# Expert phase: a separate piece order and matmul schedule for the down projection of groups that hold a single tile

A Trainium2 kernel in raw Bass, reviewed for correctness before it was run.

## The reference

~~~python
import jax, jax.numpy as jnp
from jax import lax
import numpy as np
D_MODEL = 1024
BATCH = 1
SEQ = 2048
DEPTH = 1
MIX_WIDTH = D_MODEL
GLA_HEADS = 4
GLA_DV = (MIX_WIDTH // 2) // GLA_HEADS
GLA_DK = GLA_DV // 2
GLA_GATE_RANK = 16
GLA_GATE_NORM = 16.0
GLA_CHUNK = 16
RET_HEADS = 4
RET_DK = (MIX_WIDTH // 2) // RET_HEADS
RET_DV = RET_DK
RET_CHUNK = 128
ROPE_BASE = 10000.0
N_EXPERTS = 32
TOP_K = 4
D_EXPERT = D_MODEL
SWIGLU_LIMIT = 7.0
SWIGLU_ALPHA = 1.702
EPS = 1e-6
GLA_QK = GLA_HEADS * GLA_DK
GLA_VW = GLA_HEADS * GLA_DV
RET_QK = RET_HEADS * RET_DK
RET_VW = RET_HEADS * RET_DV
MIX_IN = 2 * GLA_QK + 2 * GLA_VW + GLA_GATE_RANK + 2 * RET_QK + 2 * RET_VW
kernel_name = 'hymba_gla_retnet_moe_adaln'
def rmsnorm(x, w):
    xf = x.astype(jnp.float32)
    y = xf * lax.rsqrt(jnp.mean(xf * xf, axis=-1, keepdims=True) + EPS)
    return (y * w.astype(jnp.float32)).astype(x.dtype)
def layernorm_nobias(x, w):
    xf = x.astype(jnp.float32)
    mu = jnp.mean(xf, axis=-1, keepdims=True)
    var = jnp.mean(jnp.square(xf - mu), axis=-1, keepdims=True)
    return ((xf - mu) * lax.rsqrt(var + EPS) * w.astype(jnp.float32))
def rotary(x, positions):
    half = x.shape[-1] // 2
    inv = ROPE_BASE ** (-jnp.arange(half, dtype=jnp.float32) / half)
    ang = positions.astype(jnp.float32)[..., None] * inv
    cos = jnp.cos(ang)[:, :, None, :]
    sin = jnp.sin(ang)[:, :, None, :]
    x1, x2 = x[..., :half].astype(jnp.float32), x[..., half:].astype(jnp.float32)
    return jnp.concatenate([x1 * cos - x2 * sin, x1 * sin + x2 * cos], axis=-1).astype(x.dtype)
def chunk_state_scan(decay, U):
    def step(S, inp):
        d, u = inp
        return d * S + u, S
    _, prev = lax.scan(step, jnp.zeros_like(U[0]), (decay, U))
    return prev
def gla_chunked(q, k, v, log_a):
    B, S, H, dk = q.shape
    dv = v.shape[-1]
    C = GLA_CHUNK
    N = S // C
    q = q.reshape(B, N, C, H, dk)
    k = k.reshape(B, N, C, H, dk)
    v = v.reshape(B, N, C, H, dv)
    b = jnp.cumsum(log_a.astype(jnp.float32).reshape(B, N, C, H, dk), axis=2)
    causal = jnp.tril(jnp.ones((C, C), dtype=bool))[:, :, None, None]
    diff = b[:, :, :, None] - b[:, :, None, :]
    decay = jnp.exp(jnp.where(causal, diff, -jnp.inf))
    A = jnp.einsum('bntshd,bnshd->bnhts', decay * q[:, :, :, None], k)
    o_intra = jnp.einsum('bnhts,bnshv->bnthv', A, v)
    b_last = b[:, :, -1]
    k_up = k * jnp.exp(b_last[:, :, None] - b)
    U = jnp.einsum('bnshd,bnshv->nbhdv', k_up, v).astype(jnp.float32)
    chunk_decay = jnp.exp(b_last).transpose(1, 0, 2, 3)[..., None]
    S_prev = chunk_state_scan(chunk_decay, U)
    o_inter = jnp.einsum('bnthd,nbhdv->bnthv', q * jnp.exp(b), S_prev)
    return (o_intra + o_inter).reshape(B, S, H, dv)
def retention_chunked(q, k, v, log_gamma):
    B, S, H, dk = q.shape
    dv = v.shape[-1]
    C = RET_CHUNK
    N = S // C
    q = q.reshape(B, N, C, H, dk)
    k = k.reshape(B, N, C, H, dk)
    v = v.reshape(B, N, C, H, dv)
    idx = jnp.arange(C, dtype=jnp.float32)
    rel = idx[:, None] - idx[None, :]
    Dmask = jnp.where((rel >= 0)[None], jnp.exp(rel[None] * log_gamma[:, None, None]), 0.0)
    scores = jnp.einsum('bnthd,bnshd->bnhts', q, k) * Dmask
    o_intra = jnp.einsum('bnhts,bnshv->bnthv', scores, v)
    xi = jnp.exp((idx + 1.0)[:, None] * log_gamma[None, :])
    zeta = jnp.exp((C - 1.0 - idx)[:, None] * log_gamma[None, :])
    U = jnp.einsum('bnshd,bnshv->nbhdv', k * zeta[None, None, :, :, None], v).astype(jnp.float32)
    chunk_decay = jnp.broadcast_to(jnp.exp(C * log_gamma)[None, None, :, None, None], (N, 1, H, 1, 1))
    R_prev = chunk_state_scan(chunk_decay, U)
    o_inter = jnp.einsum('bnthd,nbhdv->bnthv', q * xi[None, None, :, :, None], R_prev)
    return (o_intra + o_inter).reshape(B, S, H, dv)
def hybrid_mixer(h, positions, w_in, w_gk2, b_gk, gla_onorm, ret_onorm, w_out):
    B, S, _ = h.shape
    sizes = [GLA_QK, GLA_QK, GLA_VW, GLA_VW, GLA_GATE_RANK, RET_QK, RET_QK, RET_VW, RET_VW]
    cuts = np.cumsum(sizes)[:-1].tolist()
    proj = h @ w_in
    gq, gk, gv, gg, glr, rq, rk, rv, rg = jnp.split(proj, cuts, axis=-1)
    gq = gq.reshape(B, S, GLA_HEADS, GLA_DK) * (GLA_DK ** -0.5)
    gk = gk.reshape(B, S, GLA_HEADS, GLA_DK)
    gv = gv.reshape(B, S, GLA_HEADS, GLA_DV)
    log_a = jax.nn.log_sigmoid((glr @ w_gk2 + b_gk).astype(jnp.float32)) / GLA_GATE_NORM
    log_a = log_a.reshape(B, S, GLA_HEADS, GLA_DK)
    o_gla = gla_chunked(gq, gk, gv, log_a)
    o_gla = rmsnorm(o_gla.astype(jnp.float32), gla_onorm) * jax.nn.silu(gg.reshape(B, S, GLA_HEADS, GLA_DV).astype(jnp.float32))
    log_gamma = jnp.log(1.0 - jnp.exp2(-5.0 - jnp.arange(RET_HEADS, dtype=jnp.float32)))
    rq = rotary(rq.reshape(B, S, RET_HEADS, RET_DK), positions)
    rk = rotary(rk.reshape(B, S, RET_HEADS, RET_DK), positions) * (RET_DK ** -0.5)
    rv = rv.reshape(B, S, RET_HEADS, RET_DV)
    o_ret = retention_chunked(rq, rk, rv, log_gamma)
    o_ret = layernorm_nobias(o_ret, ret_onorm) * jax.nn.silu(rg.reshape(B, S, RET_HEADS, RET_DV).astype(jnp.float32))
    o = jnp.concatenate([o_gla.reshape(B, S, GLA_VW), o_ret.reshape(B, S, RET_VW)], axis=-1).astype(h.dtype)
    return o @ w_out
def moe_ffn(h, w_router, b_router, w_gu, b_gu, w_down, b_down):
    B, S, D = h.shape
    T = B * S
    hf = h.reshape(T, D)
    logits = (hf @ w_router + b_router).astype(jnp.float32)
    top_val, top_idx = lax.top_k(logits, TOP_K)
    weights = jax.nn.softmax(top_val, axis=-1).astype(h.dtype)
    flat_e = top_idx.reshape(-1)
    order = jnp.argsort(flat_e)
    sorted_e = flat_e[order]
    tok = order // TOP_K
    group_sizes = jnp.bincount(flat_e, length=N_EXPERTS).astype(jnp.int32)
    xs = hf[tok]
    gu = lax.ragged_dot(xs, w_gu, group_sizes) + b_gu[sorted_e]
    gate, up = jnp.split(gu, 2, axis=-1)
    gate = jnp.minimum(gate, SWIGLU_LIMIT)
    up = jnp.clip(up, -SWIGLU_LIMIT, SWIGLU_LIMIT)
    act = (up + 1.0) * (gate * jax.nn.sigmoid(SWIGLU_ALPHA * gate))
    out = lax.ragged_dot(act.astype(h.dtype), w_down, group_sizes) + b_down[sorted_e]
    out = out * weights.reshape(-1)[order][:, None]
    y = jnp.zeros((T, D), dtype=out.dtype).at[tok].add(out)
    return y.reshape(B, S, D).astype(h.dtype)
def setup_inputs(seed: int = 0) -> dict:
    key = jax.random.key(seed)
    ks = jax.random.split(key, 24)
    f32 = jnp.float32
    L, D, E, F = DEPTH, D_MODEL, N_EXPERTS, D_EXPERT
    nrm = lambda k, shape, fan: jax.random.normal(k, shape, f32) * (fan ** -0.5)
    x = jax.random.normal(ks[0], (BATCH, SEQ, D), f32)
    c = jax.random.normal(ks[1], (BATCH, D), f32)
    positions = (jnp.arange(SEQ, dtype=jnp.int32)[None, :]
                 + jax.random.randint(ks[2], (BATCH, 1), 0, 1024, dtype=jnp.int32))
    return {
        'x': x,
        'c': c,
        'positions': positions,
        'w_ada': nrm(ks[3], (L, D, 6 * D), D),
        'b_ada': 0.02 * jax.random.normal(ks[4], (L, 6 * D), f32),
        'norm1': 1.0 + 0.05 * jax.random.normal(ks[5], (L, D), f32),
        'w_in': nrm(ks[6], (L, D, MIX_IN), D),
        'w_gk2': nrm(ks[7], (L, GLA_GATE_RANK, GLA_QK), GLA_GATE_RANK),
        'b_gk': 0.1 * jax.random.normal(ks[8], (L, GLA_QK), f32),
        'gla_onorm': 1.0 + 0.05 * jax.random.normal(ks[9], (L, GLA_DV), f32),
        'ret_onorm': 1.0 + 0.05 * jax.random.normal(ks[10], (L, RET_DV), f32),
        'w_out': nrm(ks[11], (L, MIX_WIDTH, D), MIX_WIDTH),
        'norm2': 1.0 + 0.05 * jax.random.normal(ks[12], (L, D), f32),
        'w_router': nrm(ks[13], (L, D, E), D),
        'b_router': 0.01 * jax.random.normal(ks[14], (L, E), f32),
        'w_gu': nrm(ks[15], (L, E, D, 2 * F), D),
        'b_gu': 0.02 * jax.random.normal(ks[16], (L, E, 2 * F), f32),
        'w_down': nrm(ks[17], (L, E, F, D), F),
        'b_down': 0.02 * jax.random.normal(ks[18], (L, E, D), f32),
        'norm_f': 1.0 + 0.05 * jax.random.normal(ks[19], (D,), f32),
    }
def reference(x, c, positions, w_ada, b_ada, norm1, w_in, w_gk2, b_gk, gla_onorm, ret_onorm,
              w_out, norm2, w_router, b_router, w_gu, b_gu, w_down, b_down, norm_f):
    for l in range(DEPTH):
        mod = jax.nn.silu(c) @ w_ada[l] + b_ada[l]
        sh1, sc1, g1, sh2, sc2, g2 = jnp.split(mod[:, None, :], 6, axis=-1)
        h = rmsnorm(x, norm1[l]) * (1.0 + sc1) + sh1
        x = x + g1 * hybrid_mixer(h, positions, w_in[l], w_gk2[l], b_gk[l],
                                  gla_onorm[l], ret_onorm[l], w_out[l])
        h = rmsnorm(x, norm2[l]) * (1.0 + sc2) + sh2
        x = x + g2 * moe_ffn(h, w_router[l], b_router[l], w_gu[l], b_gu[l], w_down[l], b_down[l])
    return rmsnorm(x, norm_f)
_drawn_inputs = setup_inputs
def setup_inputs(seed=0):
    import zlib
    import numpy as np
    out = dict(_drawn_inputs(seed))
    spreads = {}
    factors = {'b_router': 2.673, 'b_gu': 6.905, 'b_down': 8.0}
    for name, (base, spread) in spreads.items():
        noise = np.random.default_rng([zlib.crc32(name.encode()), seed]).standard_normal(out[name].shape)
        drawn = base * np.exp(spread * noise) if base else spread * noise
        out[name] = __import__('jax').numpy.asarray(drawn.astype(out[name].dtype))
    for name, factor in factors.items():
        out[name] = (out[name] * factor).astype(out[name].dtype)
    return out
~~~

## The kernel before

This version passed the check below.

Parts that the change does not touch are left out, as marked.

~~~python
from contextlib import ExitStack
import numpy as np
import concourse.bass as bass
from concourse import mybir
P = 128
F32 = mybir.dt.float32
F32R = mybir.dt.float32r
I32 = mybir.dt.int32
ALU = mybir.AluOpType
ACT = mybir.ActivationFunctionType
AX_X = mybir.AxisListType.X
D = 1024
S = 2048
NT = S // P
KD = D // P
N = 512
EPS = 1e-6
GH, GDK, GDV, RANK = 4, 64, 128, 16
RH, RDK = 4, 128
GATE_NORM = 16.0
SUB = 32
ROPE_BASE = 10000.0
PROJ = 3584
NC_IN = PROJ // N
GLR = 1536
C_GQ, C_GK, C_GV, C_GG = 0, 256, 512, 1024
C_RQ, C_RK, C_RV, C_RG = 1536, 2048, 2560, 3072
E = 32
TOPK = 4
GT = 3
HALF, HR = GT, P // 2
SLOTS = GT + 1
HALF_BIT = 4
ROWS = S + P
PLACES = E * NT
NG = (S * TOPK - E) // (GT * P) + E
PIECES = 4
SK = KD // PIECES
RAW = 2 * PIECES
FIELDS = 7
LIMIT = 7.0
SIG = 1.702
def w_in_column(chunk):
    return chunk * N + (RANK if chunk * N >= GLR else 0)
class Kit:
    def __init__(self, nc, ctx, phase):
        self.nc, self.ctx, self.phase, self.signals = nc, ctx, phase, []
    def sb(self, name, shape, dt=F32):
        return self.ctx.enter_context(self.nc.sbuf_tensor(f"{self.phase}_{name}", shape, dt))
    def ps(self, name, shape):
        return self.ctx.enter_context(self.nc.psum_tensor(f"{self.phase}_bank_{name}", shape, F32))
    def sem(self, name):
        self.signals.append(self.nc.alloc_semaphore(f"{self.phase}_{name}"))
# ... lines 54 to 128 left out
CONST_AT = constants()[1]
CONST_SHARED = CONST_AT["inv_freq"][0]
GAMMA_TILE = [float(np.exp(P * np.log(1.0 - 2.0 ** (-5.0 - h)))) for h in range(RH)]
def modulation_programs(nc, k, A, keep):
    FIRST, ORDER = 4, (0, 2, 1, 3)
    HK = KD // 2
# ... lines 135 to 262 left out
def projection_programs(nc, k, A, keep):
    HT = NT // 2
    CHUNKS, QUARTERS = 2 * NC_IN, 4
    QROWS = KD // QUARTERS
    raw = keep["w_raw"]
    hhi, hlo = (k.sb(n, [P, KD, HT, P], F32R) for n in ("h_hi", "h_lo"))
    MODS, PIECES = 4, 2
# ... lines 270 to 289 left out
    HALF = RDK // 2
# ... lines 291 to 296 left out
    TWO_PI = 2 * np.pi
# ... lines 298 to 300 left out
    MAGIC = 12582912.0
# ... lines 302 to 305 left out
    C_SILU, C_Q, C_K, C_V = (C_GG // N, C_RG // N), C_RQ // N, C_RK // N, C_RV // N
    C_POST = (C_Q, C_K, C_V)
# ... lines 308 to 621 left out
    def tensor(pe):
# ... lines 623 to 633 left out
        for half in range(2):
            for c in range(NC_IN):
# ... lines 636 to 638 left out
                for i in range(HT):
# ... lines 640 to 644 left out
                    for s in range(KD):
                        if g == 0 and i == 0 and s % QROWS == 0:
                            pe.wait_ge(wlo_done, s // QROWS + 1)
                        if g == 0 and i == 0 and s == KD // 2:
                            pe.wait_ge(lo_done, 6)
                        if g == 0 and i == 0 and s == KD - 2:
                            transposes(0, 1)
# ... lines 652 to 662 left out
                    if i == 0 and c - 2 in range(MODS):
                        pe.wait_ge(piece_used, (half * MODS + c - 1) * KD)
                        pe.wait_ge(mod_ready, half * MODS + c - 1)
                        nc.tensor.matmul(mod_ps[:], keep["const"]("ones"), mod_sum[:], start=True,
                                         stop=True).then_inc(mod_full, 1)
                for b in range(2 if c == 0 else 0):
                    pe.wait_ge(rlo_done, half + 1)
# ... lines 670 to 708 left out
def phase_mixer(nc, k, A, keep):
    FROM = CONST_AT["sum_to"][0]
    own_const = k.sb("const", [P, sum(w for _, w in CONST_AT.values()) - FROM])
    PAIR = GH // 2
    NSUB = P // SUB
    kcols = [SUB * (i + 1) for i in range(NSUB)]
    kfrom = [sum(kcols[:i]) for i in range(NSUB)]
    KW = sum(kcols)
    MOST_EXP = float(np.exp(80.0))
    GV, GG, RK, RV, RG = (n * N for n in range(5))
# ... lines 719 to 736 left out
    R = k.sb("ret_state", [P, RH, RDK])
# ... lines 738 to 757 left out
    with nc.Block() as block:
        @block.sync
        def _(sp):
# ... lines 761 to 794 left out
            for s, n in ((0, "gla_onorm"), (1, "ret_onorm")):
                sp.dma_start(o_norm[:, s:s + 1], A[n].rearrange("o d -> d o"),
                             allow_slow_non_contiguous=True).then_inc(w_out_in, 16)
            for n in range(2):
                for c in range(2):
# ... lines 800 to 815 left out
        def _(pool):
# ... lines 817 to 831 left out
            def gate_weights(u, j):
# ... lines 833 to 835 left out
                c = j >> 2 if isinstance(j, int) else (j >> 2).with_bounds(min_val=0, max_val=1)
                nc.gpsimd.tensor_tensor(at, at, g1[:, bass.ds(c, 1)], ALU.mult).then_inc(w_gated, 1)
            def step(i, u, j):
                if has(i, 1):
# ... lines 840 to 929 left out
        def _(dve):
# ... lines 931 to 1023 left out
            def out_weights_lo(t, u, j):
                dve.wait_ge(w_hi_done, t + 1)
                at = bass.ds(j, 1)
                nc.vector.scalar_tensor_tensor(out=w_lo[:, u, at], in0=w_out[:, u, at], scalar=o_norm[:, u:u + 1],
                                               in1=w_hi[:, u, at], op0=ALU.mult, op1=ALU.subtract).then_inc(w_lo_done, 1)
            log_decay(0)
            differences(0)
# ... lines 1031 to 1037 left out
        def _(pe):
# ... lines 1039 to 1041 left out
            def gate_logits(t):
                pe.wait_ge(ev["glr"], t + 3)
                pe.wait_ge(ev["bs"], t + 2)
                nc.tensor.matmul(b_z[:, 0:2 * P], glr[:], wgk[:], start=True, stop=True).then_inc(ev["z"], 1)
            def running_sums(t):
                pe.wait_ge(ev["la"], t + 3)
# ... lines 1048 to 1050 left out
                nc.tensor.matmul(b_run[:, 2 * P:4 * P], const("sum_after"), la[:], start=True,
                                 stop=True).then_inc(ev["run"], 1)
            def gla_turn(t, u, j):
                pe.wait_ge(early_in[u], (j + 1) * 32)
# ... lines 1055 to 1122 left out
def routing_programs(nc, k, A, keep):
# ... lines 1124 to 1174 left out
    NOWHERE = 3.0e38
    def sync(sp):
# ... lines 1177 to 1207 left out
        for n in range(RAW):
            sp.dma_start(raw[:, n], expert_piece(A, 0, n)).then_inc(first_in, 16)
        for t in range(NT - 4, NT):
            store_y(t, t % 2)
# ... lines 1212 to 1234 left out
    def scalar(act):
        act.sem_inc(h2_out, 16)
        load_ln_exp(nc)
        def first_weights_hi(n):
            act.wait_ge(first_in, RAW * 16)
            nc.scalar.copy(first[:, 0, n * SK:(n + 1) * SK], raw[:, n]).then_inc(first_hi, 1)
        def split_hi(t, u):
            act.wait_ge(ev["t1"], t + 3)
# ... lines 1243 to 1284 left out
    def vector(dve):
# ... lines 1286 to 1289 left out
        SETUP, BEFORE, PER = own.n + 1, 15, 25
# ... lines 1291 to 1298 left out
        def first_weights_lo(n, done=first_lo):
            dve.wait_ge(first_hi, n + 1)
            rows = slice(n * SK, (n + 1) * SK)
            nc.vector.tensor_tensor(first[:, 1, rows], raw[:, n], first[:, 0, rows], ALU.subtract).then_inc(done, 1)
        def split_lo(t, u):
            for b in range(2):
# ... lines 1305 to 1307 left out
        def residual(t, u, j, c):
            dve.wait_ge(ev["mm" if c else "mma"], t + 3)
            dve.wait_ge(x_in[u], (j + 1) * 16)
            cols = slice(c * N, (c + 1) * N)
            nc.vector.tensor_tensor(x2[:, u, cols], acc[:, c], x[:, u, cols], ALU.add).then_inc(ev["x2" if c else "x2a"], 1)
        def first_rows(t, u, j):
            dve.wait_ge(ev["bd"], t + 3)
# ... lines 1315 to 1442 left out
    def tensor(pe):
# ... lines 1444 to 1460 left out
        def step(i, u, j):
# ... lines 1462 to 1486 left out
            nc.tensor.matmul(sm[:, E:2 * E], const("before"), mask[:], start=True, stop=True)
            nc.tensor.matmul(sm[:, 2 * E:3 * E], const("ones"), mask[:], start=True, stop=True).then_inc(ev["rk"], 1)
            pe.wait_ge(ev["W"], now)
            pe.wait_ge(ev["wtc"], last)
# ... lines 1491 to 1515 left out
        nc.tensor.matmul(sm[:, E:2 * E], turnedT[:, 1], const("before")[0:E, 0:E], start=True, stop=True)
        nc.tensor.matmul(sm[:, 2 * E:3 * E], turnedT[:, 0], const("causal")[0:E], start=True, stop=True).then_inc(table_t, 1)
        pe.wait_ge(table_step, 1)
        for f in range(FIELDS):
# ... lines 1520 to 1523 left out
def expert_programs(nc, k, A, keep):
    const = keep["const"]
    NCH, NGU = 6, 4
# ... lines 1527 to 1544 left out
    (word_set, rec_in, g2_in, g2_set, bias_in, hi_done, lo_done, mm_done, read_done, sg_done, act_done,
     ta_done, ahi_done, alo_done, tx_done, xhi_done, xlo_done, rows_in, y_out0, y_out1, clip_step, wait_carrier,
     sg_set, word_step, next_set, token_set, share_set, rest_in, pad_set, half_step) = k.sems(
         "word_set rec_in g2_in g2_set bias_in hi_done lo_done mm_done read_done sg_done act_done "
         "ta_done ahi_done alo_done tx_done xhi_done xlo_done rows_in y_out0 y_out1 clip_step wait_carrier "
         "sg_set word_step next_set token_set share_set rest_in pad_set half_step")
    rows_left, LEFT = keep["rows_left"], 5
    y_out = [y_out0, y_out1]
    keep["lo_done"] = lo_done
    mm_piece = [k.sem(f"mm_piece{j}") for j in range(PIECES - 1)] + [mm_done]
    raw_in = [k.sem(f"raw_in{s}") for s in range(RAW)]
    gu_b = A["b_gu"].rearrange("o e n -> (o e) n")
    MOST_GATE = SIG * LIMIT / (1.0 + np.exp(-SIG * LIMIT))
    def weighted_at(c, t):
        if t == HALF:
            return half_gu[:] if c == NGU + 1 else act_row[0:HR, HALF]
        return gu[:, 1] if c == NGU + 1 and t == 0 else act_row[:, t]
    def bank(c, t):
        return c % 2 if t == 0 else t + 1
    def column(c):
        return (c % 2) * D + (c // 2) * N
    EXPERT, TILES, BEFORE, PLACE, COUNT, TOTAL, HALVES = range(FIELDS)
    WORD = 1 << 23
    def field(eng, g, f, most):
        return eng.value_load(table[0:1, bass.ds(g * FIELDS + f, 1)], min_val=0, max_val=most)
    def load_word(eng, g):
        return eng.value_load(word[0:1, bass.ds(g, 1)], min_val=0, max_val=WORD - 1)
    def full_tiles(w, shift=0):
        return (w >> shift) & (HALF_BIT - 1)
    def half_tiles(w, shift=0):
        return (w >> (shift + 2)) & 1
    def place_in(w, after=0):
        return ((w >> 14) + after).with_bounds(min_val=0, max_val=PLACES - 1)
    class Group:
        def __init__(self, eng, g):
            self.word = load_word(eng, g)
            self.T, self.H = full_tiles(self.word), half_tiles(self.word)
# ... lines 1582 to 1586 left out
        def has(self, t):
            return self.H > 0 if t == HALF else self.T > t
        def chunk_tile(self, c, t):
            if t == HALF:
                return self.before * NCH + self.U * (c + 1) + 1
            return self.before * NCH + self.U * c + (t + 2)
        def chunks_before(self, c):
            return self.before * NCH + self.U * c + 1
        def pair_tile(self, q, t):
            if t == HALF:
                return self.before * 2 + self.U * (q + 1) + 1
# ... lines 1598 to 1600 left out
        def landed(self, tiles):
            return (self.before + tiles) * 16 + 16
        def pieces(self, n):
            return self.g * (PIECES * NCH) + (n + RAW)
    def sync(sp):
# ... lines 1606 to 1609 left out
        sp.wait_ge(rows_in, 16)
        sp.dma_start(g2[:], keep["mods"][:, 3]).then_inc(g2_in, 16)
        sp.wait_ge(word_set, 1)
        word0 = load_word(sp, 0)
        sp.wait_ge(rows_in, full_tiles(word0) * 16)
        sp.sem_inc(wait_carrier, 1)
        count = field(sp, 0, COUNT, NG)
        def load_bias(of):
            sp.dma_start(bias[:], gu_b[bass.ds(of, 1), :].rearrange("o n -> (o n)").partition_broadcast(P)
                         ).then_inc(bias_in, 16)
        load_bias(field(sp, 0, EXPERT, E - 1))
        with sp.Fori(0, NG) as g:
            with sp.If(count > g):
                G = Group(sp, g)
                expert = field(sp, g, EXPERT, E - 1)
                def load(n, of):
                    sp.wait_ge(lo_done, G.pieces(n - RAW + 1))
                    sp.dma_start(raw[:, n % RAW], expert_piece(A, of, n % (PIECES * NCH))).then_inc(raw_in[n % RAW], 16)
                for n in range(RAW, PIECES * NCH):
                    load(n, expert)
                next_expert = field(sp, g + 1, EXPERT, E - 1)
                with sp.If(G.nT > 0):
                    for n in range(PIECES * NCH, PIECES * NCH + RAW):
                        if n == PIECES * NCH + RAW // 2:
                            sp.wait_ge(act_done, G.before * 2 + G.U * 2 + 1)
                            load_bias(next_expert)
                        load(n, next_expert)
                sp.nop()
    def gpsimd(pool):
        for s in (ta_done, alo_done, act_done):
            pool.sem_inc(s, 1)
        pool.sem_inc(tx_done, 1)
        def fetch_tile(t, rows=P):
            pool.indirect_dma_start(out=xs[0:rows, t], out_offset=None, in_=keep["h2"],
# ... lines 1644 to 1674 left out
        with pool.Fori(0, NG) as g:
            with pool.If(count > g):
                G = Group(pool, g)
                next_word = load_word(pool, g + 1)
                with pool.If(G.nT > 0):
                    pool.wait_ge(tx_done, G.before + G.U + 1)
                    pool.sem_inc(wait_carrier, 1)
                    place = place_in(next_word)
# ... lines 1683 to 1690 left out
                    with pool.If(G.nH > 0):
                        pool.wait_ge(rows_in, (G.before + G.U + G.nT) * 16)
                        pool.sem_inc(wait_carrier, 1)
                        fetch_tile(HALF, HR)
# ... lines 1695 to 1705 left out
                for c in (NGU, NGU + 1):
                    for t in range(SLOTS):
                        with pool.If(G.has(t)):
                            rows = HR if t == HALF else P
                            pool.wait_ge(read_done, G.chunk_tile(c, t))
                            pool.sem_inc(wait_carrier, 1)
                            pool.indirect_dma_start(
                                out=keep["y"][c - NGU],
                                out_offset=bass.IndirectOffsetOnAxis(ap=token[0:rows, t:t + 1], axis=0),
                                in_=weighted_at(c, t), in_offset=None, compute_op=ALU.add).then_inc(y_out[c - NGU], 16)
    def scalar(act):
        act.wait_ge(rows_left, LEFT)
        listed = keep["places"].rearrange("(p q) c -> p q c", p=P)
        act.dma_start(rec[:, 0:GT], listed[:, 0:GT]).then_inc(rec_in, 16)
        for s in raw_in:
            act.sem_inc(s, 16)
        for s in mm_piece:
            act.sem_inc(s, 1)
        def weights_hi(g, n, freed):
            act.wait_ge(raw_in[n % RAW], (g * (PIECES * NCH // RAW) + n // RAW + 1) * 16)
            c, j = n // PIECES, n % PIECES
            act.wait_ge(mm_piece[j], freed)
            nc.scalar.copy(whi[c % 2][:, j * SK:(j + 1) * SK], raw[:, n % RAW]).then_inc(hi_done, 1)
        def rows_hi(turn, t):
            act.wait_ge(tx_done, turn + 2)
            n = HR if t == HALF else P
            for b in range(2):
                nc.scalar.copy(xhi[:, t, 4 * b:4 * b + 4, 0:n], tx[:, b, :, 0:n]).then_inc(xhi_done, 1)
        nc.scalar.activation(act_row[:, 0, 0:1], const("eps"), ACT.Silu).then_inc(sg_set, 1)
        act.wait_ge(sg_set, 1)
        act.wait_ge(rows_in, 16)
        act.dma_start(rec[:, GT:PLACES], listed[:, GT:PLACES]).then_inc(rest_in, 16)
        rows_hi(0, 0)
        act.wait_ge(word_set, 1)
        count = field(act, 0, COUNT, NG)
        with act.Fori(0, NG) as g:
            with act.If(count > g):
                G = Group(act, g)
                nT = G.nT
                def activations_hi(q, t):
                    act.wait_ge(ta_done, G.pair_tile(q, t))
                    n = HR if t == HALF else P
                    nc.scalar.copy(ahi[:, t, 4 * q:4 * q + 4, 0:n], ta[:, :, 0:n]).then_inc(ahi_done, 1)
                def gate(q, t):
                    act.wait_ge(read_done, G.chunk_tile(2 * q, t))
                    out, gate_in = (act_row[0:HR, t], half_gu[:]) if t == HALF else (act_row[:, t], gu[:, t % 2])
                    nc.scalar.activation(out, gate_in, ACT.Silu, scale=SIG).then_inc(sg_done, 1)
# ... lines 1753 to 1765 left out
                for t in range(SLOTS):
                    with act.If(G.has(t)):
                        if t < 2:
                            act.wait_ge(y_out[t], G.landed(0))
                        gate(0, t)
                for n in range(2 * PIECES + PIECES // 2, 4 * PIECES):
                    weights_hi(g, n, G.chunks_before(n // PIECES - 1))
                for t in range(SLOTS):
                    with act.If(G.has(t)):
                        activations_hi(0, t)
                for n in range(4 * PIECES, 4 * PIECES + PIECES // 2):
                    weights_hi(g, n, G.chunks_before(3))
                for t in range(SLOTS):
                    with act.If(G.has(t)):
                        gate(1, t)
                for n in range(4 * PIECES + PIECES // 2, 5 * PIECES + PIECES // 2):
                    weights_hi(g, n, G.chunks_before(n // PIECES - 1))
                activations_hi(1, 0)
                with act.If(nT > 0):
                    rows_hi(G.before + G.U, 0)
                for n in range(5 * PIECES + PIECES // 2, 6 * PIECES):
                    weights_hi(g, n, G.chunks_before(NGU))
                for t in range(1, SLOTS):
                    with act.If(G.has(t)):
                        activations_hi(1, t)
                for half in range(2):
                    with act.If(nT > 0):
                        for n in range(half * PIECES // 2, (half + 1) * PIECES // 2):
                            weights_hi(g + 1, n, G.chunks_before(NGU + 1))
                act.nop()
    def vector(dve):
        dve.wait_ge(rows_left, LEFT)
        dve.wait_ge(keep["table_t"], 3)
        own = Steps(dve, word_step)
        own(nc.vector.tensor_copy(table[:].rearrange("o (g f) -> o f g", f=FIELDS),
                                  keep["fields"].rearrange("o (f g) -> o f g", f=FIELDS)))
        fields = table[:].rearrange("o (g f) -> o g f", f=FIELDS)
        one, made = fields[:, 0:NG + 1], word[:].unsqueeze(2)
        own(nc.vector.scalar_tensor_tensor(out=made, in0=fields[:, 1:NG + 2, TILES:TILES + 1], scalar=8.0,
                                           in1=one[:, :, TILES:TILES + 1], op0=ALU.mult, op1=ALU.add))
        own(nc.vector.scalar_tensor_tensor(out=made, in0=one[:, :, BEFORE:BEFORE + 1], scalar=64.0, in1=made,
                                           op0=ALU.mult, op1=ALU.add))
        nc.vector.scalar_tensor_tensor(out=made, in0=one[:, :, PLACE:PLACE + 1], scalar=16384.0, in1=made,
                                       op0=ALU.mult, op1=ALU.add).then_inc(word_set, 1)
        dve.wait_ge(word_set, 1)
        def weights_lo(g, n):
            dve.wait_ge(hi_done, g * (PIECES * NCH) + n + 1)
            c, j = n // PIECES, n % PIECES
            rows = slice(j * SK, (j + 1) * SK)
            nc.vector.tensor_tensor(wlo[c % 2][:, rows], raw[:, n % RAW], whi[c % 2][:, rows],
                                    ALU.subtract).then_inc(lo_done, 1)
        def rows_lo(turn, t):
            n = HR if t == HALF else P
            for b in range(2):
                dve.wait_ge(xhi_done, turn * 2 + (b + 1))
                at = slice(4 * b, 4 * b + 4)
                out = xhi[:, t, at, HR:P] if t == HALF else xlo[:, t, at]
                nc.vector.tensor_tensor(out, tx[:, b, :, 0:n], xhi[:, t, at, 0:n], ALU.subtract).then_inc(xlo_done, 1)
        def join(G, c):
            dve.wait_ge(mm_done, G.chunk_tile(c, HALF))
            lo = acc[HR:P, bank(c, HALF)]
            if c < NGU:
                ins = nc.vector.tensor_tensor(half_lo[:], lo, bias[HR:P, column(c):column(c) + N], ALU.add)
            else:
                ins = nc.vector.tensor_copy(half_lo[:], lo)
            ins.then_inc(half_step, 1)
            dve.wait_ge(half_step, G.halves * 8 + (c + 1 if c < NGU else 2 * c - 3))
        def gate_bias(G, g, q, t):
            c = 2 * q
            if t == HALF:
                if q == 0:
                    dve.wait_ge(y_out[1], G.landed(0))
                    dve.wait_ge(act_done, G.before * 2 + 1)
                else:
                    dve.wait_ge(act_done, G.pair_tile(0, HALF))
                join(G, c)
                nc.vector.tensor_tensor(half_gu[:], acc[0:HR, bank(c, t)], half_lo[:], ALU.add).then_inc(read_done, 1)
                return
            if q == 0 and t == 0:
# ... lines 1845 to 1847 left out
            if q == 0 and t < 2:
                dve.wait_ge(act_done, G.before * 2 + 1)
            elif t < 2:
                dve.wait_ge(act_done, G.before * 2 + G.U + 1)
            else:
                dve.wait_ge(sg_done, G.pair_tile(q, t - 2) - 1)
            dve.wait_ge(mm_done, G.chunk_tile(c, t))
            nc.vector.tensor_tensor(gu[:, t % 2], acc[:, bank(c, t)], bias[:, column(c):column(c) + N],
                                    ALU.add).then_inc(read_done, 1)
        def up_times_gate(G, q, t):
            c, u = 2 * q + 1, t % 2
            if t == HALF:
                dve.wait_ge(sg_done, G.pair_tile(q, t) - 1)
                join(G, c)
                nc.vector.scalar_tensor_tensor(out=half_gu[:], in0=acc[0:HR, bank(c, t)], scalar=1.0, in1=half_lo[:],
                                               op0=ALU.add, op1=ALU.add).then_inc(read_done, 1)
                dve.wait_ge(read_done, G.chunk_tile(c, t))
                nc.vector.tensor_scalar(half_gu[:], half_gu[:], LIMIT + 1.0, 1.0 - LIMIT, ALU.min, ALU.max
                                        ).then_inc(clip_step, 1)
                dve.wait_ge(clip_step, G.pair_tile(q, t) - 1)
                nc.vector.scalar_tensor_tensor(out=act_row[0:HR, t], in0=act_row[0:HR, t], scalar=float(MOST_GATE),
                                               in1=half_gu[:], op0=ALU.min, op1=ALU.mult).then_inc(act_done, 1)
                return
            dve.wait_ge(mm_done, G.chunk_tile(c, t))
            if t < 2:
                dve.wait_ge(sg_done, G.before * 2 + G.U * (q + 1))
            else:
                dve.wait_ge(act_done, G.pair_tile(q, t - 2))
            nc.vector.scalar_tensor_tensor(out=gu[:, u], in0=acc[:, bank(c, t)], scalar=1.0,
                                           in1=bias[:, column(c):column(c) + N], op0=ALU.add,
                                           op1=ALU.add).then_inc(read_done, 1)
            dve.wait_ge(read_done, G.chunk_tile(c, t))
            nc.vector.tensor_scalar(gu[:, u], gu[:, u], LIMIT + 1.0, 1.0 - LIMIT, ALU.min, ALU.max).then_inc(clip_step, 1)
            dve.wait_ge(clip_step, G.pair_tile(q, t) - 1)
            nc.vector.scalar_tensor_tensor(out=act_row[:, t], in0=act_row[:, t], scalar=float(MOST_GATE),
                                           in1=gu[:, u], op0=ALU.min, op1=ALU.mult).then_inc(act_done, 1)
# ... lines 1884 to 1892 left out
        with dve.Fori(0, NG) as g:
            with dve.If(count > g):
                G = Group(dve, g)
                G.halves = field(dve, g, HALVES, E)
                nT = G.nT
                def activations_lo(q, t):
                    s = slice(4 * q, 4 * q + 4)
                    dve.wait_ge(ahi_done, G.pair_tile(q, t) - 1)
                    out, n = (ahi[:, t, s, HR:P], HR) if t == HALF else (alo[:, t, s], P)
                    nc.vector.tensor_tensor(out, ta[:, :, 0:n], ahi[:, t, s, 0:n], ALU.subtract).then_inc(alo_done, 1)
                def weigh(c, t):
                    cols = slice((c - NGU) * N, (c - NGU + 1) * N)
                    if t == HALF:
                        join(G, c)
                        nc.vector.tensor_tensor(half_lo[:], acc[0:HR, bank(c, t)], half_lo[:], ALU.add).then_inc(half_step, 1)
                        dve.wait_ge(half_step, G.halves * 8 + 2 * (c - 1))
                        nc.vector.scalar_tensor_tensor(out=weighted_at(c, t), in0=half_lo[:], scalar=share[0:HR, t:t + 1],
                                                       in1=g2[0:HR, cols], op0=ALU.mult, op1=ALU.mult).then_inc(read_done, 1)
                        return
                    dve.wait_ge(mm_done, G.chunk_tile(c, t))
                    if c == NGU and t == 0:
                        dve.wait_ge(share_set, G.g * 2 + 2)
# ... lines 1915 to 1918 left out
                    nc.vector.scalar_tensor_tensor(
                        out=weighted_at(c, t), in0=acc[:, bank(c, t)],
                        scalar=share[:, t:t + 1],
                        in1=g2[:, cols], op0=ALU.mult, op1=ALU.mult).then_inc(read_done, 1)
                def own_rows_lo(t):
                    with dve.If(G.T > t):
                        rows_lo(G.turn(t), t)
                def own_half_lo(after):
                    with dve.If(G.half_at == after):
                        rows_lo(G.turn(HALF), HALF)
                for c in range(NGU):
                    for n in range(PIECES):
                        if c == 0 and n % 2 == 0:
                            own_rows_lo(n // 2 + 1)
                            own_half_lo(n // 2 + 1)
                        weights_lo(g, PIECES * (c + 1) + n)
                    if c == 0:
                        own_half_lo(GT)
                    for t in range(SLOTS):
                        with dve.If(G.has(t)):
                            if c == 2:
                                activations_lo(0, t)
                            if c % 2 == 0:
                                gate_bias(G, g, c // 2, t)
                            else:
                                up_times_gate(G, c // 2, t)
                activations_lo(1, 0)
                for n in range(5 * PIECES, 5 * PIECES + PIECES // 2):
                    weights_lo(g, n)
                with dve.If(nT > 0):
                    rows_lo(G.before + G.U, 0)
                for n in range(5 * PIECES + PIECES // 2, 6 * PIECES):
                    weights_lo(g, n)
                for t in range(1, GT):
                    with dve.If(G.T > t):
                        activations_lo(1, t)
                        weigh(NGU, t - 1)
                with dve.If(G.H > 0):
                    activations_lo(1, HALF)
                for t in range(GT):
                    with dve.If(G.T == t + 1):
                        weigh(NGU, t)
                with dve.If(G.H > 0):
                    weigh(NGU, HALF)
                with dve.If(nT > 0):
                    for n in range(PIECES):
                        weights_lo(g + 1, n)
                for t in range(SLOTS):
# ... lines 1967 to 1969 left out
    def tensor(pe):
# ... lines 1971 to 1975 left out
        def activations(G, q, t):
            pe.wait_ge(act_done, G.pair_tile(q, t))
            pe.wait_ge(alo_done, G.pair_tile(q, t) - 1)
            for s in range(4):
                mm = nc.tensor.transpose(ta[:, s], act_row[:, t, s * P:(s + 1) * P], ident)
# ... lines 1981 to 1989 left out
        with pe.Fori(0, NG) as g:
            with pe.If(count > g):
                G = Group(pe, g)
                nT = G.nT
                def next_row():
                    with pe.If(nT > 0):
                        pe.wait_ge(rows_in, (G.before + G.U + G.nT) * 16)
                        pe.wait_ge(xlo_done, (G.before + G.U) * 2 + 2)
                        rows(0)
                def own_half(after):
                    with pe.If(G.half_at == after):
                        pe.wait_ge(rows_in, (G.before + G.U) * 16)
                        pe.wait_ge(xlo_done, G.turn(HALF) * 2 + 2)
                        rows(HALF)
                def own_rows(t):
                    with pe.If(G.T > t):
                        pe.wait_ge(rows_in, (G.before + G.T) * 16)
                        pe.wait_ge(xlo_done, G.turn(t) * 2 + 2)
                        rows(t)
                for c in range(NCH):
                    pe.wait_ge(lo_done, G.pieces(PIECES * c + 1))
                    for t in range(SLOTS):
                        with pe.If(G.has(t)):
                            if c == 0:
                                pe.wait_ge(xlo_done, G.turn(t) * 2 + 4)
                            if t > 0:
                                pe.wait_ge(read_done, G.chunk_tile(c - 1, t) if c else G.chunks_before(0))
                            elif c >= 2:
                                pe.wait_ge(read_done, G.chunk_tile(c - 2, 0))
                            a_hi, a_lo = (xhi, xlo) if c < NGU else (ahi, alo)
                            for s in range(KD):
                                if s and s % SK == 0:
                                    mm.then_inc(mm_piece[s // SK - 1], 1)
                                    if t == 0:
                                        pe.wait_ge(lo_done, G.pieces(PIECES * c + s // SK + 1))
                                if c == 2 and s == KD - 1:
                                    activations(G, 0, t)
                                if c == NGU - 1 and t == 1 and s == KD - 1:
                                    activations(G, 1, 0)
                                if c == NGU and t == 0:
                                    if s == 0:
                                        pe.wait_ge(alo_done, G.before * 2 + G.U + 1)
                                    if s == KD // 2:
                                        with pe.If(G.T < 2):
                                            activations(G, 1, t)
                                        next_row()
                                if c == NGU and s == KD // 2:
                                    pe.wait_ge(alo_done, G.pair_tile(1, t))
                                    if t + 1 < GT:
                                        with pe.If(G.T > t + 1):
                                            activations(G, 1, t + 1)
                                    if t < GT:
                                        with pe.If(G.half_at == t + 1):
                                            activations(G, 1, HALF)
                                if c == 0 and s == 1 and t < GT:
                                    if t + 1 < GT:
                                        own_rows(t + 1)
                                    own_half(t + 1)
                                out, w_hi, w_lo = acc[:, bank(c, t)], whi[c % 2][:, s], wlo[c % 2][:, s]
                                if t == HALF:
                                    nc.tensor.matmul(out, a_hi[:, t, s], w_hi, start=(s == 0), stop=False)
                                    mm = nc.tensor.matmul(out, a_hi[:, t, s], w_lo, start=False, stop=(s == KD - 1))
                                else:
                                    mm = split_product(nc, out, a_hi[:, t, s], a_lo[:, t, s], w_hi, w_lo, s == 0,
                                                       s == KD - 1)
                            mm.then_inc(mm_done, 1)
                pe.wait_ge(read_done, G.chunk_tile(NGU, 0))
                pe.nop()
    keep["y_out"], keep["warm"], keep["finish_carrier"] = y_out, share[:, SLOTS:], wait_carrier
    keep["expert_homes"] = xs, bias, act_row, gu, g2
    keep["y_rows_added"] = lambda eng: field(eng, 0, TOTAL, NG * SLOTS)
    return sync, gpsimd, scalar, vector, tensor
def finish_programs(nc, k, A, keep):
    const, y_out, y_rows = keep["const"], keep["y_out"], keep["y_rows_added"]
    xs, bias, act_row, gu, g2 = keep["expert_homes"]
    homes = [keep["raw"][:, i // 4, 2 * (i % 4):2 * (i % 4) + 2].rearrange("p s n -> p (s n)") for i in range(8)]
    homes += [xs[:, t] for t in range(SLOTS)] + [bias[:, j * D:(j + 1) * D] for j in range(2)]
    homes += [act_row[:, 2 * j:2 * j + 2].rearrange("p s n -> p (s n)") for j in range(2)]
    y, nf, squares = homes, g2[:], gu[:, 0].bitcast(mybir.dt.bfloat16)
    ssq, rms, rinv = (gu[:, 1, j * NT:(j + 1) * NT] for j in range(3))
    nf_in, sq_done, rms_done, inv_done, done, out_done, warmed = k.sems(
        "nf_in sq_done rms_done inv_done done out_done warmed")
# ... lines 2072 to 2075 left out
    BEHIND = 4
    EARLY = 8 + SLOTS + 2
    def sync(sp):
        total = y_rows(sp)
        def load(half, i):
            sp.dma_start(y[i][:, half * N:(half + 1) * N], y_t[half][:, i]).then_inc(y_in[i], 16)
        sp.wait_ge(y_out[0], total * 16 + 16)
# ... lines 2083 to 2151 left out
def program(nc, A, out):
    def dram(name, shape, dt=F32):
        return nc.dram_tensor(name, shape, dt, kind="Internal").ap()
# ... lines 2155 to 2193 left out
_INS = ['x', 'c', 'positions', 'w_ada', 'b_ada', 'norm1', 'w_in', 'w_gk2', 'b_gk', 'gla_onorm', 'ret_onorm', 'w_out',
        'norm2', 'w_router', 'b_router', 'w_gu', 'b_gu', 'w_down', 'b_down', 'norm_f']
def kernel(**inputs):
# ... lines 2197 to 2201 left out
    A = {n: nc.dram_tensor("in_" + n, a.shape, mybir.dt.from_np(a.dtype), kind="ExternalInput").ap()
         for n, a in arrays.items()}
    out = nc.dram_tensor("out", (1, S, D), F32, kind="ExternalOutput").ap()
# ... lines 2205 to 2208 left out
~~~

## The change

In a group with one tile, the down projection's first chunk needs activations of both halves, so TensorE waits between its halves for the second set to be transposed and split. The change gives such groups their own path. The first halves of both down-projection chunks run before the second halves, the first of them as soon as the first four activation blocks are ready. Four weight pieces swap places in the stream through `piece_at` so that weights arrive in that order, and ScalarE and VectorE defer the next group's rows until after the last weight pieces. Groups with two or more tiles keep the old schedule.

~~~diff
--- before.py
+++ after.py
@@ -1562,8 +1562,11 @@
     def bank(c, t):
         return c % 2 if t == 0 else t + 1
     def column(c):
         return (c % 2) * D + (c // 2) * N
+    LATE = range(4 * PIECES + PIECES // 2, 5 * PIECES + PIECES // 2)
+    def piece_at(n, alone):
+        return n ^ 6 if alone and n in LATE else n
     EXPERT, TILES, BEFORE, PLACE, COUNT, TOTAL, HALVES = range(FIELDS)
     WORD = 1 << 23
     def field(eng, g, f, most):
         return eng.value_load(table[0:1, bass.ds(g * FIELDS + f, 1)], min_val=0, max_val=most)
@@ -1621,12 +1624,21 @@
         with sp.Fori(0, NG) as g:
             with sp.If(count > g):
                 G = Group(sp, g)
                 expert = field(sp, g, EXPERT, E - 1)
-                def load(n, of):
+                def load(n, of, alone=False):
                     sp.wait_ge(lo_done, G.pieces(n - RAW + 1))
-                    sp.dma_start(raw[:, n % RAW], expert_piece(A, of, n % (PIECES * NCH))).then_inc(raw_in[n % RAW], 16)
-                for n in range(RAW, PIECES * NCH):
+                    piece = piece_at(n, alone) % (PIECES * NCH)
+                    sp.dma_start(raw[:, n % RAW], expert_piece(A, of, piece)).then_inc(raw_in[n % RAW], 16)
+                for n in range(RAW, LATE.start):
+                    load(n, expert)
+                with sp.If(G.U > 1):
+                    for n in LATE:
+                        load(n, expert)
+                with sp.If(G.U < 2):
+                    for n in LATE:
+                        load(n, expert, alone=True)
+                for n in range(LATE.stop, PIECES * NCH):
                     load(n, expert)
                 next_expert = field(sp, g + 1, EXPERT, E - 1)
                 with sp.If(G.nT > 0):
                     for n in range(PIECES * NCH, PIECES * NCH + RAW):
@@ -1720,11 +1732,11 @@
         for s in raw_in:
             act.sem_inc(s, 16)
         for s in mm_piece:
             act.sem_inc(s, 1)
-        def weights_hi(g, n, freed):
+        def weights_hi(g, n, freed, alone=False):
             act.wait_ge(raw_in[n % RAW], (g * (PIECES * NCH // RAW) + n // RAW + 1) * 16)
-            c, j = n // PIECES, n % PIECES
+            c, j = piece_at(n, alone) // PIECES, n % PIECES
             act.wait_ge(mm_piece[j], freed)
             nc.scalar.copy(whi[c % 2][:, j * SK:(j + 1) * SK], raw[:, n % RAW]).then_inc(hi_done, 1)
         def rows_hi(turn, t):
             act.wait_ge(tx_done, turn + 2)
@@ -1777,15 +1789,24 @@
                     weights_hi(g, n, G.chunks_before(3))
                 for t in range(SLOTS):
                     with act.If(G.has(t)):
                         gate(1, t)
-                for n in range(4 * PIECES + PIECES // 2, 5 * PIECES + PIECES // 2):
-                    weights_hi(g, n, G.chunks_before(n // PIECES - 1))
-                activations_hi(1, 0)
-                with act.If(nT > 0):
-                    rows_hi(G.before + G.U, 0)
-                for n in range(5 * PIECES + PIECES // 2, 6 * PIECES):
-                    weights_hi(g, n, G.chunks_before(NGU))
+                with act.If(G.U > 1):
+                    for n in LATE:
+                        weights_hi(g, n, G.chunks_before(n // PIECES - 1))
+                    activations_hi(1, 0)
+                    with act.If(nT > 0):
+                        rows_hi(G.before + G.U, 0)
+                    for n in range(LATE.stop, 6 * PIECES):
+                        weights_hi(g, n, G.chunks_before(NGU))
+                with act.If(G.U < 2):
+                    for n in LATE:
+                        weights_hi(g, n, G.chunks_before(piece_at(n, True) // PIECES - 1), alone=True)
+                    activations_hi(1, 0)
+                    for n in range(LATE.stop, 6 * PIECES):
+                        weights_hi(g, n, G.chunks_before(NGU))
+                    with act.If(nT > 0):
+                        rows_hi(G.before + G.U, 0)
                 for t in range(1, SLOTS):
                     with act.If(G.has(t)):
                         activations_hi(1, t)
                 for half in range(2):
@@ -1807,11 +1828,11 @@
                                            op0=ALU.mult, op1=ALU.add))
         nc.vector.scalar_tensor_tensor(out=made, in0=one[:, :, PLACE:PLACE + 1], scalar=16384.0, in1=made,
                                        op0=ALU.mult, op1=ALU.add).then_inc(word_set, 1)
         dve.wait_ge(word_set, 1)
-        def weights_lo(g, n):
+        def weights_lo(g, n, alone=False):
             dve.wait_ge(hi_done, g * (PIECES * NCH) + n + 1)
-            c, j = n // PIECES, n % PIECES
+            c, j = piece_at(n, alone) // PIECES, n % PIECES
             rows = slice(j * SK, (j + 1) * SK)
             nc.vector.tensor_tensor(wlo[c % 2][:, rows], raw[:, n % RAW], whi[c % 2][:, rows],
                                     ALU.subtract).then_inc(lo_done, 1)
         def rows_lo(turn, t):
@@ -1930,9 +1951,15 @@
                     for n in range(PIECES):
                         if c == 0 and n % 2 == 0:
                             own_rows_lo(n // 2 + 1)
                             own_half_lo(n // 2 + 1)
-                        weights_lo(g, PIECES * (c + 1) + n)
+                        if c < NGU - 1 or n < PIECES // 2:
+                            weights_lo(g, PIECES * (c + 1) + n)
+                    if c == NGU - 1:
+                        for alone, chosen in ((False, G.U > 1), (True, G.U < 2)):
+                            with dve.If(chosen):
+                                for n in LATE[0:PIECES // 2]:
+                                    weights_lo(g, n, alone)
                     if c == 0:
                         own_half_lo(GT)
                     for t in range(SLOTS):
                         with dve.If(G.has(t)):
@@ -1941,15 +1968,24 @@
                             if c % 2 == 0:
                                 gate_bias(G, g, c // 2, t)
                             else:
                                 up_times_gate(G, c // 2, t)
-                activations_lo(1, 0)
-                for n in range(5 * PIECES, 5 * PIECES + PIECES // 2):
-                    weights_lo(g, n)
-                with dve.If(nT > 0):
-                    rows_lo(G.before + G.U, 0)
-                for n in range(5 * PIECES + PIECES // 2, 6 * PIECES):
-                    weights_lo(g, n)
+                with dve.If(G.U > 1):
+                    activations_lo(1, 0)
+                    for n in LATE[PIECES // 2:]:
+                        weights_lo(g, n)
+                    with dve.If(nT > 0):
+                        rows_lo(G.before + G.U, 0)
+                    for n in range(LATE.stop, 6 * PIECES):
+                        weights_lo(g, n)
+                with dve.If(G.U < 2):
+                    weights_lo(g, LATE[PIECES // 2], alone=True)
+                    activations_lo(1, 0)
+                    weights_lo(g, LATE[PIECES // 2 + 1], alone=True)
+                    for n in range(LATE.stop, 6 * PIECES):
+                        weights_lo(g, n)
+                    with dve.If(nT > 0):
+                        rows_lo(G.before + G.U, 0)
                 for t in range(1, GT):
                     with dve.If(G.T > t):
                         activations_lo(1, t)
                         weigh(NGU, t - 1)
@@ -2005,9 +2041,9 @@
                     with pe.If(G.T > t):
                         pe.wait_ge(rows_in, (G.before + G.T) * 16)
                         pe.wait_ge(xlo_done, G.turn(t) * 2 + 2)
                         rows(t)
-                for c in range(NCH):
+                def chunk(c):
                     pe.wait_ge(lo_done, G.pieces(PIECES * c + 1))
                     for t in range(SLOTS):
                         with pe.If(G.has(t)):
                             if c == 0:
@@ -2052,8 +2088,33 @@
                                 else:
                                     mm = split_product(nc, out, a_hi[:, t, s], a_lo[:, t, s], w_hi, w_lo, s == 0,
                                                        s == KD - 1)
                             mm.then_inc(mm_done, 1)
+                def alone_half(c, half):
+                    for s in range(half * KD // 2, (half + 1) * KD // 2):
+                        if s % SK == 0:
+                            at = LATE.start - PIECES // 2 + half * PIECES + (c - NGU) * (PIECES // 2) + s % (KD // 2) // SK
+                            pe.wait_ge(lo_done, G.pieces(at + 1))
+                        mm = split_product(nc, acc[:, bank(c, 0)], ahi[:, 0, s], alo[:, 0, s], whi[c % 2][:, s],
+                                           wlo[c % 2][:, s], s == 0, s == KD - 1)
+                        if s % SK == SK - 1:
+                            mm.then_inc(mm_piece[s // SK], 1)
+                for c in range(NGU):
+                    chunk(c)
+                with pe.If(G.U > 1):
+                    for c in range(NGU, NCH):
+                        chunk(c)
+                with pe.If(G.U < 2):
+                    pe.wait_ge(alo_done, G.before * 2 + G.U + 1)
+                    pe.wait_ge(read_done, G.chunk_tile(NGU - 2, 0))
+                    alone_half(NGU, 0)
+                    activations(G, 1, 0)
+                    pe.wait_ge(read_done, G.chunk_tile(NGU - 1, 0))
+                    alone_half(NGU + 1, 0)
+                    next_row()
+                    pe.wait_ge(alo_done, G.pair_tile(1, 0))
+                    alone_half(NGU, 1)
+                    alone_half(NGU + 1, 1)
                 pe.wait_ge(read_done, G.chunk_tile(NGU, 0))
                 pe.nop()
     keep["y_out"], keep["warm"], keep["finish_carrier"] = y_out, share[:, SLOTS:], wait_carrier
     keep["expert_homes"] = xs, bias, act_row, gu, g2
~~~

## The check

The check is the build for the chip, then a run in the instruction-level simulator with its race detector on. The run must end, and the outputs must be finite and agree with the reference within bounds. The ways it can end:

A. it passes
B. a data race: two accesses to the same memory (SBUF, PSUM or DRAM) that nothing orders, a PSUM bank conflict among them
C. a semaphore race: a wait that different increments can meet, or an increment or clear that is not ordered with a wait and can change what the wait sees
D. deadlock or hang: instructions wait on each other for ever, whether the build finds the cycle, the simulator stops, or the run times out
E. NaN or inf turns up in an output or on the way
F. wrong values: finite, but they differ from the reference by more than the check allows
G. a read of memory that was never written or still holds another tile's data, or an access out of bounds
H. the build refuses the kernel: no space, an operand or instruction that the hardware rules do not allow, or a check of the builder such as low-precision accumulation
I. the chip stops the program with an error

## The review, before the run

**Numbers.** `PIECES`=4, `SK`=2, `RAW`=8, `NGU`=4, and `LATE` is 18..21. `n ^ 6` maps 18→20, 19→21, 20→18 and 21→19. In the old code piece p belongs to chunk p//4, rows (p%4)*2 onward. A lone group should therefore stream chunk 4 rows 0:4, chunk 5 rows 0:4, chunk 4 rows 4:8, chunk 5 rows 4:8.

**TensorE's expectation.** In `alone_half`, `at` is 16, 17 for (chunk 4, half 0), 18, 19 for (5, 0), 20, 21 for (4, 1) and 22, 23 for (5, 1). This matches the swapped stream. Turn 18 must therefore hold chunk 5, s=0,1.

**Destination of the split (least trusted).** `weights_hi` and `weights_lo` both compute `c, j = piece_at(n, alone) // PIECES, n % PIECES`. The chunk comes from the swapped piece, but the row block comes from the unswapped turn. XOR with 6 also flips bit 1 of n, so j is off by two on all four late turns:
- n=18 loads piece 20 and writes `whi[1][:, 4:6]`; it should be 0:2.
- n=19 loads piece 21 and writes `whi[1][:, 6:8]`; it should be 2:4.
- n=20 loads piece 18 and writes `whi[0][:, 0:2]`; it should be 4:6.
- n=21 loads piece 19 and writes `whi[0][:, 2:4]`; it should be 6:8.

Turns 16 and 17 have just put chunk 4's first half into `whi[0][:, 0:4]`, so turns 20 and 21 overwrite live data.

**What orders the overwrite.** ScalarE at n=20 waits for three things:
- `raw_in[4]`, whose load waited only for `lo_done` through turn 12.
- `mm_piece[0]` at `chunks_before(3)`, which means chunks 0 to 2 have finished on s=0,1.
- In program order, n=19's `mm_done` at `chunks_before(4)`, which means chunk 3 has finished.

None of these follows chunk 4's matmuls on s=0,1. TensorE enters `alone_half(NGU, 0)` right after chunk 3, needing only `lo_done` for 16 and 17, `alo_done` and `read_done`. It reads `whi[0][:, 0:2]` while ScalarE is free to write it. VectorE's write of `wlo[0][:, 0:2]` at n=20 waits only for `hi_done` and is unordered against the same matmuls. The engines have no other ordering between them, so this is a data race and the detector should report it.

**Values.** Without the detector the sums would still be wrong. Chunk 4's second half multiplies chunk 2's leftovers in `whi[0][:, 4:8]`, and chunk 5's first half multiplies chunk 3's. All of that memory has been written, so the result is finite.

**Is the path taken?** An expert averages 256 rows, and the modulation shift skews loads. Small experts make U=1 groups near certain.

**Checked and sound:**
- Loads: slot `n % RAW` and `raw_in[n % RAW]` keep stream order, and each load still waits for `lo_done` of the slot's previous user.
- Increments: `alone_half` raises each `mm_piece[j]` once per chunk. Chunk 4's `mm_done` precedes chunk 5's, so `weigh(NGU, 0)` waiting for 6·before+6 is met by chunk 4.
- `hi_done` and `lo_done` still rise 24 times per group on either path.
- Progress: hi 18 and 19 need only chunk 3. `activations(G, 1, 0)` needs `up_times_gate`, which follows lo 19. `activations_lo(1, 0)` follows lo 20, which needs no later matmul. No cycle appears.
- PSUM: chunks 4 and 5 accumulate in banks 0 and 1, so two open groups do not clear each other's written bits. `read_done` for chunks 2 and 3 guards each bank's reuse.
- Rows for the next group: `rows_hi` and `rows_lo` move later on both engines, and `next_row` still precedes them.
- U=1 means tile 0 alone, so omitting `HALF` is right.
- Build: no new buffers, operands or dtypes.

A 2%, B 79%, C 2%, D 3%, E 1%, F 11%, G 1%, H 1%, I 0%.

Forecast: B

## The result

The version failed with a data race.

~~~text
RaceCondition: Single-core race (core 0)
WRITE(weights_first) without proper synchronization with prior op READ(weights_first) which is DVE instruction #1849, but this WRITE is only synchronized with DVE instructions through #1848.
Prior Instruction I-10447 : DVE TensorTensor wait:S[tok_hi_done]>=R[DVE_tmp_10443] out=[dt.float32r@weights_first_set+4096:[[8192, 128], [1, 1024]]] in=[dt.float32@weights_raw_set:[[8192, 128], [1, 1024]], dt.float32r@weights_first_set:[[8192, 128], [1, 1024]]] op=AluOpType.subtract  update:S[tok_lo_done]++1
Current Instruction I-8890 : ACT TensorCopy wait:S[tok_mm_piece0]>=R[Activation_tmp_8786] out=[dt.float32r@weights_first_set:[[8192, 128], [1, 1024]]] in=[dt.float32@weights_raw_set+4096:[[8192, 128], [1, 1024]]]  update:S[tok_hi_done]++1
~~~

## The repair

A later version passed the same check. Against the failing version:

~~~diff
--- before.py
+++ after.py
@@ -1729,19 +1729,19 @@
         act.wait_ge(rows_left, LEFT)
         listed = keep["places"].rearrange("(p q) c -> p q c", p=P)
         act.dma_start(rec[:, 0:GT], listed[:, 0:GT]).then_inc(rec_in, 16)
         for s in raw_in:
             act.sem_inc(s, 16)
         for s in mm_piece:
             act.sem_inc(s, 1)
         def weights_hi(g, n, freed, alone=False):
             act.wait_ge(raw_in[n % RAW], (g * (PIECES * NCH // RAW) + n // RAW + 1) * 16)
-            c, j = piece_at(n, alone) // PIECES, n % PIECES
+            c, j = divmod(piece_at(n, alone), PIECES)
             act.wait_ge(mm_piece[j], freed)
             nc.scalar.copy(whi[c % 2][:, j * SK:(j + 1) * SK], raw[:, n % RAW]).then_inc(hi_done, 1)
         def rows_hi(turn, t):
             act.wait_ge(tx_done, turn + 2)
             n = HR if t == HALF else P
             for b in range(2):
                 nc.scalar.copy(xhi[:, t, 4 * b:4 * b + 4, 0:n], tx[:, b, :, 0:n]).then_inc(xhi_done, 1)
         nc.scalar.activation(act_row[:, 0, 0:1], const("eps"), ACT.Silu).then_inc(sg_set, 1)
         act.wait_ge(sg_set, 1)
@@ -1825,19 +1825,19 @@
         own(nc.vector.scalar_tensor_tensor(out=made, in0=fields[:, 1:NG + 2, TILES:TILES + 1], scalar=8.0,
                                            in1=one[:, :, TILES:TILES + 1], op0=ALU.mult, op1=ALU.add))
         own(nc.vector.scalar_tensor_tensor(out=made, in0=one[:, :, BEFORE:BEFORE + 1], scalar=64.0, in1=made,
                                            op0=ALU.mult, op1=ALU.add))
         nc.vector.scalar_tensor_tensor(out=made, in0=one[:, :, PLACE:PLACE + 1], scalar=16384.0, in1=made,
                                        op0=ALU.mult, op1=ALU.add).then_inc(word_set, 1)
         dve.wait_ge(word_set, 1)
         def weights_lo(g, n, alone=False):
             dve.wait_ge(hi_done, g * (PIECES * NCH) + n + 1)
-            c, j = piece_at(n, alone) // PIECES, n % PIECES
+            c, j = divmod(piece_at(n, alone), PIECES)
             rows = slice(j * SK, (j + 1) * SK)
             nc.vector.tensor_tensor(wlo[c % 2][:, rows], raw[:, n % RAW], whi[c % 2][:, rows],
                                     ALU.subtract).then_inc(lo_done, 1)
         def rows_lo(turn, t):
             n = HR if t == HALF else P
             for b in range(2):
                 dve.wait_ge(xhi_done, turn * 2 + (b + 1))
                 at = slice(4 * b, 4 * b + 4)
                 out = xhi[:, t, at, HR:P] if t == HALF else xlo[:, t, at]
~~~

## Which parts matter

Each of these was run through the same check:

- only the part of the repair at lines 1738 to 1738 (from `c, j = piece_at(n, alone) // PIECES, n % PIECES`) of the failing version: failed with a data race ("RaceCondition: Single-core race (core 0) / WRITE(weights_split) without proper synchronization with prior op READ(weights_split) which is PE instruction #5731, but this WRITE is only synchronized with PE instructions through #5723. / Prior Instruction I-12446 :  PE Matmult out=[dt.float32@tok_bank_acc_set+512:[[2560, 128], [1, 512]]] in=[dt.float32r@weights_split_set+6144:[[16384, 128], [1, 512]], dt.float32r@weights_split_set+8704:[[16384, 128], [1, 128]]] start_tensor_calc=False stop_tensor_calc=False tile_size=(128, 128) tile_position=(0, 0) ")
- only the part of the repair at lines 1834 to 1834 (from `c, j = piece_at(n, alone) // PIECES, n % PIECES`) of the failing version: failed with a data race, as before

## Why

The two faulty lines are the same line in `weights_hi` and `weights_lo`: `c, j = piece_at(n, alone) // PIECES, n % PIECES`. The chunk `c` follows the reordered piece, but the row block `j` follows the unreordered turn. `n ^ 6` flips bit 1 as well as bit 2, so on turns 18 to 21 of a lone group `j` is off by two. Turn 20 carries piece 18, which is chunk 4, rows 4:6. The code sends it to `whi[0][:, 0:2]` and waits on `mm_piece[0]`.

The message shows this turn. The ACT copy reads `weights_raw_set+4096`. A slot of `raw` holds 1024 elements per partition, so this is slot 4, which means turn 4, 12 or 20. It writes the first two rows of `weights_first_set` and waits on `tok_mm_piece0`.

The DVE subtraction uses slot 0, so it is turn 0, 8 or 16. All three belong to even chunks, so `weights_first` is weight buffer 0. Turns 4 and 12, and turn 20 of the ordinary path, go to buffer 1. Only turn 20 of a lone group goes from slot 4 to buffer 0.

The unordered reader is the subtraction of turn 16, which reads `whi[0][:, 0:2]` to make the low part of chunk 4's rows 0:2. Before turn 20 ScalarE has learnt the following about VectorE:
- The load of turn 20 waited for `lo_done` of turn 12.
- Turn 19 waited for the end of chunk 3, for which TensorE needed `lo_done` through turn 15.
- `gate(1, 0)` waited for `read_done` from `gate_bias(G, g, 1, 0)`.

In a lone group that `gate_bias` addition directly precedes `weights_lo(g, 16)` on VectorE. This fits "only synchronized with DVE instructions through #1848" against read #1849. By the code the same write is also unordered against TensorE's `alone_half(NGU, 0)` on s=0 and 1. The report shown does not name that pair.

The repair is `c, j = divmod(piece_at(n, alone), PIECES)` in both functions. Turn 20 then writes `whi[0][:, 4:6]` and waits on `mm_piece[2]` for chunk 2. Chunk 2's matmuls on s=4 themselves waited for `lo_done` of turn 10, the last subtraction to read those rows. Turns 18 and 19 go to chunk 5's rows 0:2 and 2:4, and turn 21 to chunk 4's rows 6:8. This is the order that `alone_half` counts on. It is a cure: the weights land where they are used, and the wait names the block being overwritten.

Both lines are needed. With only the line in `weights_lo` repaired, the run still failed with a data race, which fits ScalarE still writing `whi[0][:, 0:2]` on turn 20.

With only the line in `weights_hi` repaired, the race moved to `weights_split`. Turn 18's ScalarE copy then waits on `mm_piece[0]`, which covers only s=0 and 1 of chunk 3. VectorE learns of TensorE through `hi_done`, yet still writes `wlo[1][:, 4:6]`. The matmul printed writes accumulator offset 512, which is bank 1. Its operand offsets fit s=4 with the low weights. Three matmuls per s from s=2 would make it the eighth after the last ordered one, as 5731 − 5723 says. `split_product` and the buffer layouts are left out, and that report is cut before the current instruction, so this part is inference.

The swapped loads, the `freed` arguments and TensorE's new order were left unchanged and passed with the repair. The size of the value error was not run.

## On a chip

Yes: by the code, in a lone group rows 4:8 of chunk 4's weights and rows 0:4 of chunk 5's are never put where the matmuls meant to use them read, so the output would be wrong whatever the timing (not run on a chip). The overwrite race adds to this, since the Trainium skill's "Trainium Architecture — The Big Picture" calls unsynchronised access by two engines to the same memory a real hazard.

## The review in hindsight

The review was right in letter and cause. The deciding step was "The chunk comes from the swapped piece, but the row block comes from the unswapped turn", followed by the table of four destinations and the list of what turn 20 waits for.

One real gap is a missing reader. The review set ScalarE's overwrite of `whi[0][:, 0:2]`, and VectorE's overwrite of `wlo[0][:, 0:2]`, against TensorE's matmuls, which holds by the code, but it named no other reader. The tool reported VectorE's read of `whi[0][:, 0:2]` in the subtraction of turn 16. The line `raw[:, n % RAW], whi[c % 2][:, rows]` in `weights_lo` shows that reader. Following ScalarE's last wait on VectorE, `read_done` in `gate(1, 0)`, would have shown that the ordering stops one instruction short of it.

## What to carry to other kernels

When a change permutes the order of work, derive every coordinate of the destination, and the semaphore that guards it, from the permuted index. Keep the unpermuted index only for what follows the stream, such as ring slots and running counts. When two engines derive the same destination separately, repair both: here each repair alone still raced. For an overwritten buffer, list every engine that reads it, including one that derives a second value from it, and check how far the writer's waits reach on each.
